# Retention-and-attention mix phase: output normalisation split into an early gain multiply and a later fused scale-and-residual add, plus a new q/k prefetch schedule in the attention phase

A Trainium2 kernel in raw Bass, reviewed for correctness before it was run.

## The reference

~~~python
import jax, jax.numpy as jnp
from jax import lax
import numpy as np
D_MODEL = 1024
BATCH = 1
SEQ = 2048
DEPTH = 1
MIX_WIDTH = D_MODEL
RET_HEADS = 8
RET_WIDTH = MIX_WIDTH // 2
RET_V_DIM = RET_WIDTH // RET_HEADS
RET_QK_DIM = RET_V_DIM // 2
RET_CHUNK = 128
RET_ROT_BASE = 10000.0
ATT_HEADS = 8
ATT_WIDTH = MIX_WIDTH - RET_WIDTH
ATT_HEAD_DIM = ATT_WIDTH // ATT_HEADS
DILATED_PATTERNS = ((128, 1), (512, 4), (2048, 16))
ATT_BLOCK = 128
ROPE_THETA = 500000.0
ROPE_DIM = ATT_HEAD_DIM // 4
D_FF = -(-8 * D_MODEL // (3 * 256)) * 256
RMS_EPS = 1e-6
GN_EPS = 1e-5
PROJ_SPLITS = (RET_HEADS * RET_QK_DIM, RET_HEADS * RET_QK_DIM, RET_WIDTH, RET_WIDTH,
               ATT_WIDTH, ATT_WIDTH, ATT_WIDTH)
PROJ_WIDTH = sum(PROJ_SPLITS)
kernel_name = 'hybrid_retention_dilated_attn_block'
def rms_norm(x, g):
    xf = x.astype(jnp.float32)
    y = xf * lax.rsqrt(jnp.mean(xf * xf, axis=-1, keepdims=True) + RMS_EPS)
    return (y * g.astype(jnp.float32)).astype(x.dtype)
def apply_rotary(x, pos, inv_freq):
    rot = 2 * inv_freq.shape[0]
    ang = pos.astype(jnp.float32)[:, :, None] * inv_freq[None, None, :]
    cos = jnp.cos(ang)[:, :, None, :]
    sin = jnp.sin(ang)[:, :, None, :]
    xr = x[..., :rot].astype(jnp.float32)
    x1, x2 = xr[..., :rot // 2], xr[..., rot // 2:]
    out = jnp.concatenate([x1 * cos - x2 * sin, x1 * sin + x2 * cos], axis=-1).astype(x.dtype)
    return jnp.concatenate([out, x[..., rot:]], axis=-1)
def retention_branch(q, k, v, g, pos):
    B, S, H, dk = q.shape
    dv = v.shape[-1]
    inv_freq = 1.0 / (RET_ROT_BASE ** jnp.linspace(0.0, 1.0, dk // 2, dtype=jnp.float32))
    q = apply_rotary(q, pos, inv_freq)
    k = apply_rotary(k, pos, inv_freq) * (dk ** -0.5)
    C = RET_CHUNK
    N = S // C
    log_g = jnp.log1p(-jnp.exp2(-5.0 - jnp.arange(H, dtype=jnp.float32)))
    idx = jnp.arange(C, dtype=jnp.float32)
    diff = idx[:, None] - idx[None, :]
    inner_decay = jnp.where(diff >= 0, jnp.exp(log_g[:, None, None] * jnp.maximum(diff, 0.0)), 0.0)
    q_decay = jnp.exp(log_g[:, None] * (idx + 1.0)[None, :])
    k_decay = jnp.exp(log_g[:, None] * (C - 1.0 - idx)[None, :])
    chunk_decay = jnp.exp(log_g * C)
    qc = q.reshape(B, N, C, H, dk)
    kc = k.reshape(B, N, C, H, dk)
    vc = v.reshape(B, N, C, H, dv)
    scores = jnp.einsum('bnchd,bnmhd->bnhcm', qc, kc) * inner_decay
    inner = jnp.einsum('bnhcm,bnmhe->bnche', scores, vc)
    kv = jnp.einsum('bnchd,hc,bnche->nbhde', kc, k_decay, vc)
    def step(state, kv_i):
        return chunk_decay[None, :, None, None] * state + kv_i, state
    _, prev_states = lax.scan(step, jnp.zeros((B, H, dk, dv), dtype=kv.dtype), kv)
    cross = jnp.einsum('bnchd,nbhde,hc->bnche', qc, prev_states, q_decay)
    out = (inner + cross).reshape(B, S, H, dv).astype(jnp.float32)
    mu = jnp.mean(out, axis=-1, keepdims=True)
    var = jnp.mean(jnp.square(out - mu), axis=-1, keepdims=True)
    out = ((out - mu) * lax.rsqrt(var + GN_EPS)).astype(v.dtype)
    return (out * jax.nn.silu(g)).reshape(B, S, H * dv)
def dilated_pattern(q, k, v, window, dilation):
    B, S, H, D = q.shape
    Lc = S // dilation
    wc = window // dilation
    nb = -(-Lc // ATT_BLOCK)
    Lp = nb * ATT_BLOCK
    def to_classes(t):
        return t.reshape(B, Lc, dilation, H, D).transpose(0, 2, 3, 1, 4)
    qc = jnp.pad(to_classes(q), ((0, 0), (0, 0), (0, 0), (0, Lp - Lc), (0, 0)))
    qb = qc.reshape(B, dilation, H, nb, ATT_BLOCK, D)
    kv_pad = ((0, 0), (0, 0), (0, 0), (ATT_BLOCK, Lp - Lc), (0, 0))
    kb = jnp.pad(to_classes(k), kv_pad).reshape(B, dilation, H, nb + 1, ATT_BLOCK, D)
    vb = jnp.pad(to_classes(v), kv_pad).reshape(B, dilation, H, nb + 1, ATT_BLOCK, D)
    kcat = jnp.concatenate([kb[:, :, :, :-1], kb[:, :, :, 1:]], axis=-2)
    vcat = jnp.concatenate([vb[:, :, :, :-1], vb[:, :, :, 1:]], axis=-2)
    s = jnp.einsum('brhnqd,brhnkd->brhnqk', qb, kcat).astype(jnp.float32) * (D ** -0.5)
    a = jnp.arange(ATT_BLOCK)
    kk = jnp.arange(2 * ATT_BLOCK)
    blk = jnp.arange(nb)
    dist = ATT_BLOCK + a[:, None] - kk[None, :]
    key_idx = blk[:, None] * ATT_BLOCK - ATT_BLOCK + kk[None, :]
    mask = ((dist >= 0) & (dist <= wc))[None, :, :] & (key_idx >= 0)[:, None, :]
    s = jnp.where(mask, s, -jnp.inf)
    m = jnp.max(s, axis=-1, keepdims=True)
    p = jnp.exp(s - m)
    den = jnp.sum(p, axis=-1)
    o = jnp.einsum('brhnqk,brhnkd->brhnqd', p.astype(v.dtype), vcat).astype(jnp.float32) / den[..., None]
    lse = m[..., 0] + jnp.log(den)
    o = o.reshape(B, dilation, H, Lp, D)[:, :, :, :Lc].transpose(0, 3, 1, 2, 4).reshape(B, S, H, D)
    lse = lse.reshape(B, dilation, H, Lp)[:, :, :, :Lc].transpose(0, 3, 1, 2).reshape(B, S, H)
    return o, lse
def dilated_attention_branch(q, k, v, pos):
    B, S, H, D = q.shape
    inv_freq = ROPE_THETA ** (-jnp.arange(0, ROPE_DIM, 2, dtype=jnp.float32) / ROPE_DIM)
    q = apply_rotary(q, pos, inv_freq)
    k = apply_rotary(k, pos, inv_freq)
    outs, lses = [], []
    for window, dilation in DILATED_PATTERNS:
        o, lse = dilated_pattern(q, k, v, window, dilation)
        outs.append(o)
        lses.append(lse)
    w = jax.nn.softmax(jnp.stack(lses, axis=0), axis=0)
    out = jnp.sum(w[..., None] * jnp.stack(outs, axis=0), axis=0)
    return out.astype(v.dtype).reshape(B, S, H * D)
def setup_inputs(seed: int = 0) -> dict:
    key = jax.random.key(seed)
    ks = jax.random.split(key, 12)
    def gain(k):
        return 1.0 + 0.05 * jax.random.normal(k, (DEPTH, D_MODEL), jnp.float32)
    x = jax.random.normal(ks[0], (BATCH, SEQ, D_MODEL), jnp.float32)
    offsets = jax.random.randint(ks[1], (BATCH, 1), 0, 4096, dtype=jnp.int32)
    positions = (jnp.arange(SEQ, dtype=jnp.int32)[None, :] + offsets).astype(jnp.int32)
    w_in = jax.random.normal(ks[2], (DEPTH, D_MODEL, PROJ_WIDTH), jnp.float32) * D_MODEL ** -0.5
    w_out = jax.random.normal(ks[3], (DEPTH, MIX_WIDTH, D_MODEL), jnp.float32) * MIX_WIDTH ** -0.5
    w_gate = jax.random.normal(ks[4], (DEPTH, D_MODEL, D_FF), jnp.float32) * D_MODEL ** -0.5
    w_up = jax.random.normal(ks[5], (DEPTH, D_MODEL, D_FF), jnp.float32) * D_MODEL ** -0.5
    w_down = jax.random.normal(ks[6], (DEPTH, D_FF, D_MODEL), jnp.float32) * D_FF ** -0.5
    return {'x': x, 'positions': positions, 'w_in': w_in, 'w_out': w_out,
            'g_pre_mix': gain(ks[7]), 'g_post_mix': gain(ks[8]),
            'g_pre_ffn': gain(ks[9]), 'g_post_ffn': gain(ks[10]),
            'w_gate': w_gate, 'w_up': w_up, 'w_down': w_down}
def reference(x, positions, w_in, w_out, g_pre_mix, g_post_mix, g_pre_ffn, g_post_ffn, w_gate, w_up, w_down):
    B, S, _ = x.shape
    split_idx = list(np.cumsum(PROJ_SPLITS)[:-1])
    for l in range(DEPTH):
        h = rms_norm(x, g_pre_mix[l])
        proj = h @ w_in[l]
        rq, rk, rv, rg, aq, ak, av = jnp.split(proj, split_idx, axis=-1)
        ret = retention_branch(rq.reshape(B, S, RET_HEADS, RET_QK_DIM),
                               rk.reshape(B, S, RET_HEADS, RET_QK_DIM),
                               rv.reshape(B, S, RET_HEADS, RET_V_DIM),
                               rg.reshape(B, S, RET_HEADS, RET_V_DIM), positions)
        att = dilated_attention_branch(aq.reshape(B, S, ATT_HEADS, ATT_HEAD_DIM),
                                       ak.reshape(B, S, ATT_HEADS, ATT_HEAD_DIM),
                                       av.reshape(B, S, ATT_HEADS, ATT_HEAD_DIM), positions)
        mix = jnp.concatenate([ret, att], axis=-1) @ w_out[l]
        x = x + rms_norm(mix, g_post_mix[l])
        h = rms_norm(x, g_pre_ffn[l])
        f = (jax.nn.silu(h @ w_gate[l]) * (h @ w_up[l])) @ w_down[l]
        x = x + rms_norm(f, g_post_ffn[l])
    return x
_drawn_inputs = setup_inputs
def setup_inputs(seed=0):
    import zlib
    import numpy as np
    out = dict(_drawn_inputs(seed))
    spreads = {}
    factors = {}
    for name, (base, spread) in spreads.items():
        noise = np.random.default_rng([zlib.crc32(name.encode()), seed]).standard_normal(out[name].shape)
        drawn = base * np.exp(spread * noise) if base else spread * noise
        out[name] = __import__('jax').numpy.asarray(drawn.astype(out[name].dtype))
    for name, factor in factors.items():
        out[name] = (out[name] * factor).astype(out[name].dtype)
    return out
~~~

## The kernel before

This version passed the check below.

Parts that the change does not touch are left out, as marked.

~~~python
import math
from contextlib import ExitStack
import concourse.bass as bass
from concourse import mybir
F32 = mybir.dt.float32
F32R = mybir.dt.float32r
I32 = mybir.dt.int32
ACT = mybir.ActivationFunctionType
ALU = mybir.AluOpType
AX = mybir.AxisListType
P = 128
SEQ = 2048
DM = 1024
KT = DM // P
CHUNKS = SEQ // P
GROUP = 512
GROUPS = SEQ // GROUP
RET_HEADS, RET_DK, RET_DV = 8, 32, 64
ATT_HEADS, ATT_D = 8, 64
RET_QK = RET_HEADS * RET_DK
WIDTH = RET_HEADS * RET_DV
PROJ = 2 * RET_QK + 5 * WIDTH
RQ, RK, RV, RG = 0, RET_QK, 2 * RET_QK, 2 * RET_QK + WIDTH
AQ = RG + WIDTH
AK, AV = AQ + WIDTH, AQ + 2 * WIDTH
ROPE = ATT_D // 4
D_FF = 2816
PATTERNS = (1, 4, 16)
RMS_EPS, GN_EPS = 1e-6, 1e-5
NEG = -1e30
AO_W = 2 * ATT_D + 4
class Mem:
# ... lines 33 to 35 left out
    def sb(self, name, shape, dt=F32, side="left"):
        return self.ctx.enter_context(self.nc.sbuf_tensor(f"{self.phase}_{name}", shape, dt, side=side))
    def ps(self, name, shape, dt=F32):
        return self.ctx.enter_context(self.nc.psum_tensor(f"{self.phase}_psum_{name}", shape, dt))
    def sem(self, name):
        self.given.append(self.nc.alloc_semaphore(f"{self.phase}_{name}"))
# ... lines 42 to 51 left out
SECTIONS = ((RG // 256, 1, "silu"), (RQ // 256, 2, "ret"), (AQ // 256, 4, "att"), (RG // 256 + 1, 1, "silu"))
QK_DMAS = 12
HALVES = (slice(0, GROUP), slice(GROUP, SEQ))
VALUE_LOADS = 3 * CHUNKS // 4
FRAME = 8192
FRAMES = 1664
AREA = FRAMES + 17 * FRAME
# ... lines 59 to 81 left out
def project(nc, D, first):
    pairs = sum(n for _, n, _ in SECTIONS)
    NR, NX, NS = 4, 2, 4
    C_ADDED = 2
    SWAP = {"ret": [(i + RET_DK // 2) % RET_DK for i in range(RET_DK)],
            "att": [(i + ROPE // 2) % ROPE if i < ROPE else i for i in range(32)]}
    with ExitStack() as ctx:
# ... lines 89 to 112 left out
        LATE = (QK_DMAS - 2, QK_DMAS - 1, 2 * QK_DMAS - 2, 2 * QK_DMAS - 1)
# ... lines 114 to 136 left out
        VALUES = 2 * CHUNKS
# ... lines 138 to 144 left out
        with nc.Block() as block:
# ... lines 146 to 249 left out
            def _(dve):
# ... lines 251 to 312 left out
                def shuffle(kind, pos, i):
# ... lines 314 to 317 left out
                    nc.vector.stream_shuffle(swap[:, i % 2, :], rows[:, i % NR, :], SWAP[kind]).then_inc(shuffled, 1)
                def add(pos, i):
                    q = 8 * (pos - ROT0) + i
                    dve.wait_ge(scaled, q + 1)
                    nc.vector.tensor_tensor(rows[:, i % NR, :], rows[:, i % NR, :], swap[:, i % 2, :], ALU.add).then_inc(added, 1)
                def lows(pos, i):
                    a = 8 * (pos - ATT0) + i
# ... lines 325 to 328 left out
                for kind, begin, end, shift in sections():
                    rotated = kind in ("ret", "att")
                    def body(pair, more=True):
                        pos = pair + shift
                        for s in range(2):
# ... lines 334 to 418 left out
            def _(act):
# ... lines 420 to 424 left out
                def square(c):
# ... lines 426 to 429 left out
                    if c >= NS:
                        act.wait_ge(meaned, c - NS + 1)
                    nc.scalar.activation(xn[:, c % 2, :], xin[:, c % NX, :], ACT.Square, accum_out=sumsq[:, x:x + 1]).then_inc(summed, 1)
                def high_v_w(i, ks):
                    for k in ks:
# ... lines 435 to 490 left out
            def _(pool):
                nc.gpsimd.memset(minus_half[:], -0.5).then_inc(half_set, 1)
                pool.wait_ge(half_set, 1)
                for c in range(CHUNKS):
                    x = c % NS
# ... lines 496 to 502 left out
                MAGIC = 1.5 * 2.0 ** 23
                pool.wait_ge(late_consts, 48)
                then(nc.gpsimd.memset(quarter[:], math.pi / 2))
                for n, (kind, c) in enumerate((("ret", 2), ("att", 0))):
# ... lines 507 to 521 left out
                for kind, begin, end, shift in sections():
# ... lines 523 to 526 left out
                    with pool.Fori(begin, end) as pair:
                        for i in range(8):
                            q = 8 * (pair + shift - ROT0) + i
                            t = slice(i % GROUPS * GROUP, (i % GROUPS + 1) * GROUP)
                            pool.wait_ge(shuffled, q + 1)
                            nc.gpsimd.tensor_tensor(swap[:, i % 2, :], swap[:, i % 2, :], sinT[:, t], ALU.mult).then_inc(scaled0, 1)
                            pool.wait_ge(scaled0, q + 1)
                            nc.gpsimd.tensor_tensor(rows[:, i % NR, :], rows[:, i % NR, :], cosT[:, t], ALU.mult).then_inc(scaled, 1)
    first["row_free"], first["rows_stored"] = row_free, 16 * ((VALUES + 8 * pairs) // NR) + 16
    return [sem for sem in m.given if sem not in row_free]
# ... lines 537 to 543 left out
def attention(nc, D, w_out, spent, first):
    blocks = attention_blocks()
    NB = len(blocks)
    NU = ATT_HEADS // 2
    ALL = NU * NB
    SCALE = ATT_D ** -0.5
    NS, AHEAD, TURNED = 3, 4, 3
    RING = 16
    OW = ATT_D + 1
    NEAR = CHUNKS
    with ExitStack() as ctx:
# ... lines 555 to 576 left out
        C_O = 2
        C_SCORED, C_PERMUTED = 1, 1
# ... lines 579 to 593 left out
            tile = first["near"][s][1][lower][h] if d == 1 else k_by4[:, lower, h]
            return tile[:, at - (P if before else 0):at + P]
        with nc.Block() as block:
            @block.sync
            def _(sp):
                def store(u, j):
                    p, t0, d, _ = blocks[j]
                    sp.wait_ge(o_copied, NB * u + j + 1 + C_O)
                    dst = D["att_out"][p, t0:t0 + d * (P - 1) + 1:d, :]
                    sp.dma_start(dst[:, bass.ds(u * AO_W, AO_W)], orow[:, j % RING, :]).then_inc(stored[j % RING], 16)
                def unit(u, s, more=True):
                    sp.wait_ge(permuted, BY_16 * u + C_PERMUTED)
                    sp.sem_inc(waited, 1)
                    sp.wait_ge(scored, NB * u + C_SCORED)
                    sp.sem_inc(waited, 1)
                    n = 0
                    for j in range(NB):
                        store(u, j)
                        if more and j % 7 in (0, 2, 4, 5) and n < 2 * QK_DMAS:
                            load_qk(sp, D, first, u + 1, 1 - s, n)
                            n += 1
                        if more and j and j % 4 == 0:
                            load_values(sp, D, first, u + 1, j // 4 - 1)
                        if not more and j % 10 == 2 and j < 40:
                            k = 2 * (j // 10)
                            sp.dma_start(w_out[:, k:k + 2], D["w_out"][k * P:(k + 2) * P].rearrange("(k p) n -> p k n", p=P)).then_inc(consts, 16)
                    if more:
                        load_values(sp, D, first, u + 1, VALUE_LOADS - 1)
                for r, free in enumerate(first["row_free"]):
                    sp.wait_ge(free, first["rows_stored"])
                with sp.Fori(0, NU // 2 - 1) as it:
                    unit(2 * it, 0)
                    unit(2 * it + 1, 1)
                unit(NU - 2, 0)
                unit(NU - 1, 1, more=False)
                for r in range(RING):
# ... lines 630 to 634 left out
            def _(pe):
                pe.sem_inc(scored, C_SCORED)
                def scores(n):
                    u, j = divmod(n, NB)
                    if j == 0:
                        pe.wait_ge(qk_first, 16 * QK_DMAS * u + 16 * QK_DMAS)
                    if j == GROUP // P:
                        pe.wait_ge(qk_rest, 16 * QK_DMAS * u + 16 * QK_DMAS)
                    if j == NEAR:
                        pe.wait_ge(permuted, BY_16 * u + BY_4 + C_PERMUTED)
# ... lines 645 to 738 left out
            def _(pool):
# ... lines 740 to 744 left out
                with pool.Fori(0, NU // 2) as it:
                    for s in range(2):
                        u = 2 * it + s
                        q_near, k_near = first["near"][s]
                        pool.wait_ge(qk_first, 16 * QK_DMAS * u + 16 * QK_DMAS)
                        pool.wait_ge(qk_rest, 16 * QK_DMAS * u + 16 * QK_DMAS)
                        pool.wait_ge(scored, NB * u + C_SCORED)
                        pool.sem_inc(waited, 1)
# ... lines 753 to 760 left out
WIDE = FRAMES + 22 * FRAME
MOVED = {0: 17, 1: 18, 2: 19, 3: 20, 17: 0, 18: 1, 19: 2, 20: 3}
def frame(n, offset=0):
    return FRAMES + MOVED.get(n, n) * FRAME + offset
NARROW = WIDE + 47104
def mix(nc, D, w_out, ident, bank, spent):
    NU = 2
    HU = RET_HEADS // NU
    SCALE = ATT_D ** -0.5
    QW = ATT_HEADS // 2 * AO_W
    ROOT = DM ** -0.5
# ... lines 772 to 803 left out
    hT = place("hT", [P, KT, P], WIDE + 34816)
    gain_mix = place("gain_mix", [P, DM], WIDE + 38912)
    gain_ffn = place("gain_ffn", [P, DM], WIDE + 43008)
    ssq = place("ssq", [P, 4], NARROW + 64)
    minus_half = place("minus_half", [P, RET_HEADS], NARROW + 96)
    tp = bank[:, 0:2, :].rearrange("p b (k q) -> p (b k) q", q=P)
    s_ps = bank[:, 2:4, :].rearrange("p u (h q) -> p u h q", q=P)
    o_ps = bank[:, 4, :].rearrange("p (h e) -> p h e", e=RET_DV)
    kv_ps = bank[:, 5, :].rearrange("p (u e) -> p u e", u=NU)
    y_ps = bank[:, 6:8, :]
    def values(s):
        return qkv[:, s, 4:8, :].rearrange("p k q -> p (k q)")
    names = ("waited consts w_split w_hi_split zeroed turned k_done q_ready q_dec_ready "
             "scored prob_done output kv_done kv_masked state_done squared var_sum var_done "
             "rooted ret_done maxed differed exped dens_done sum_done recip_done weighted parted parts_a att_done "
             "mix_turned gated hi_a hi_b lo_a lo_b y0_done y_done y_sq y_mean y_root y_scaled x1_done half_set x_sq x_mean x_root "
             "h2_done h_turned h_copied").split()
    S = {n: m.sem(n) for n in names}
    qkv_loaded, att_loaded = m.sems("qkv_loaded", 2), m.sems("att_loaded", 2)
    x_loaded = m.sems("x_loaded", 2)
    x1_stored, h_stored = m.sem("x1_stored"), m.sem("h_stored")
    late_consts = m.sem("late_consts")
    nc.clear_and_free_semaphores(spent)
    CONSTS = 4
    LAG_MIX, LAG_OUT, LAG_H = 1, 2, 3
    FIRST, LAST = LAG_H + 1, CHUNKS - 2
    def steps(eng, step, then=None):
        for c in range(FIRST):
            step(c, c % 2, lambda lag, c=c: 0 <= c - lag < CHUNKS)
        with eng.Fori(0, (LAST - FIRST) // 2) as it:
            for s in range(2):
                step(2 * it + (FIRST + s), s, lambda lag: True)
        for c in range(LAST, CHUNKS + LAG_H - 1):
            step(c, c % 2, lambda lag, c=c: 0 <= c - lag < CHUNKS)
            if then is not None:
                then(c)
    def later(d):
        return not isinstance(d, int) or d > 0
    def wait_loaded(eng, sem, c, s, each):
# ... lines 843 to 845 left out
            eng.wait_ge(sem, 8 * each * (c - s) + 16 * each)
    def store_x1(sp, d):
        sp.wait_ge(S["x1_done"], d + 1)
        sp.sem_inc(S["waited"], 1)
        sp.dma_start(D["x1"][bass.ts(d, P), :], x1[:]).then_inc(x1_stored, 16)
    def store_h(sp, d):
        sp.wait_ge(S["h_copied"], d + 1)
        sp.sem_inc(S["waited"], 1)
        sp.dma_start(D["h"][:, bass.ts(d, P)].rearrange("(k p) t -> p k t", p=P), hT[:]).then_inc(h_stored, 16)
    def turn_h(pe, d):
        pe.wait_ge(S["h2_done"], d + 1)
        pe.wait_ge(S["h_copied"], d)
        for i in range(KT):
            last = nc.tensor.transpose(tp[:, i, :], h2[:, i * P:(i + 1) * P], ident[:])
        last.then_inc(S["h_turned"], 1)
    def make_x1(dve, d, s):
        dve.wait_ge(S["y_sq"], 2 * d + 2)
        nc.vector.scalar_tensor_tensor(ssq[:, 1:2], ssq[:, 0:1], RMS_EPS, ssq[:, 1:2], ALU.add, ALU.add).then_inc(S["y_mean"], 1)
        dve.wait_ge(S["y_root"], d + 1)
        if later(d):
            dve.wait_ge(x1_stored, 16 * d)
            dve.wait_ge(S["h2_done"], d)
        for half in range(2):
            cols = slice(half * GROUP, (half + 1) * GROUP)
            nc.vector.scalar_tensor_tensor(x1[:, cols], y_ps[:, half, :], ssq[:, 1:2], gain_mix[:, cols],
                                           ALU.mult, ALU.mult).then_inc(S["y_scaled"], 1)
        dve.wait_ge(S["y_scaled"], 2 * d + 2)
        wait_loaded(dve, x_loaded[s], d, s, 1)
        nc.vector.tensor_tensor(x1[:], x1[:], xin[:, s], ALU.add).then_inc(S["x1_done"], 1)
    def make_h2(dve, d):
        dve.wait_ge(S["x_sq"], d + 1)
        nc.vector.tensor_scalar(ssq[:, 3:4], ssq[:, 2:3], RMS_EPS, None, ALU.add).then_inc(S["x_mean"], 1)
        dve.wait_ge(S["x_root"], d + 1)
        if later(d):
            dve.wait_ge(S["h_turned"], d)
        nc.vector.scalar_tensor_tensor(h2[:], x1[:], ssq[:, 3:4], gain_ffn[:], ALU.mult, ALU.mult).then_inc(S["h2_done"], 1)
    def square_y(act, d):
        act.wait_ge(S["y_done"], d + 1)
        nc.scalar.activation(row_squares[:, 0, GROUP:], y_ps[:, 1, :], ACT.Square, scale=ROOT,
                             accum_out=ssq[:, 1:2]).then_inc(S["y_sq"], 1)
    def square_x(act, d):
        act.wait_ge(S["x1_done"], d + 1)
        nc.scalar.activation(row_squares[:, 1, :], x1[:], ACT.Square, scale=ROOT, accum_out=ssq[:, 2:3]).then_inc(S["x_sq"], 1)
    def copy_h(act, d):
        act.wait_ge(S["h_turned"], d + 1)
# ... lines 891 to 893 left out
    def root_y(pool, d):
        pool.wait_ge(S["y_mean"], d + 1)
        nc.gpsimd.tensor_tensor(ssq[:, 1:2], ssq[:, 1:2], minus_half[:, 0:1], ALU.pow).then_inc(S["y_root"], 1)
    def root_x(pool, d):
        pool.wait_ge(S["x_mean"], d + 1)
        nc.gpsimd.tensor_tensor(ssq[:, 3:4], ssq[:, 3:4], minus_half[:, 0:1], ALU.pow).then_inc(S["x_root"], 1)
    def sync(sp, fed):
        def taken():
# ... lines 902 to 916 left out
        for tile, name in ((head_cols, "head_cols"), (chunk_decay, "chunk_decay")):
            sp.dma_start(tile[:], D[name]).then_inc(late_consts, 16)
        sp.dma_start(gain_mix[:], D["g_post_mix"].broadcast_to([P, DM])).then_inc(late_consts, 16)
        sp.dma_start(gain_ffn[:], D["g_pre_ffn"].broadcast_to([P, DM])).then_inc(late_consts, 16)
        def step(c, s, on):
            more = on(0) and (not isinstance(c, int) or c + 1 < CHUNKS)
# ... lines 923 to 931 left out
            if on(LAG_OUT):
                if isinstance(c, int) and c == LAG_OUT:
                    sp.wait_ge(S["w_split"], KT)
                sp.dma_start(xin[:, s], D["x"][bass.ts(c - LAG_OUT, P), :]).then_inc(x_loaded[s], 16)
            if more:
                if later(c):
                    sp.wait_ge(S["gated"], c)
                    taken()
                    sp.wait_ge(S["parted"], 3 * c)
# ... lines 941 to 945 left out
    def tensor(pe):
        def step(c, s, on):
            if on(0):
                wait_loaded(pe, qkv_loaded[s], c, s, 3)
                if later(c):
                    if on(LAG_H + 1):
                        pe.wait_ge(S["h_copied"], c - LAG_H)
                    elif on(LAG_MIX + 1):
                        pe.wait_ge(S["lo_b"], c - 1)
                    else:
                        pe.wait_ge(S["k_done"], c)
                for u in range(NU):
                    last = nc.tensor.transpose(tp[:, 4 + u, :], qkv[:, s, 2 + u, :], ident[:])
                last.then_inc(S["turned"], 1)
                for u in range(NU):
                    pe.wait_ge(S["q_ready"], 2 * c + u + 1)
                    if later(c):
                        pe.wait_ge(S["prob_done"], 2 * c + u - 1)
                    nc.tensor.matmul(s_ps[:, u], qkv[:, s, 2 + u, :], q_heads[:, u], start=True, stop=True).then_inc(S["scored"], 1)
            if on(LAG_OUT):
                d = c - LAG_OUT
                if isinstance(c, int) and d == 0:
                    pe.wait_ge(S["w_split"], KT)
                pe.wait_ge(S["lo_b"], d + 1)
                if later(d):
                    pe.wait_ge(S["y_scaled"], 2 * d - 1)
                out_half(0, s).then_inc(S["y0_done"], 1)
            if on(LAG_MIX):
                d = c - LAG_MIX
                pe.wait_ge(S["ret_done"], d + 1)
                pe.wait_ge(S["att_done"], d + 1)
                if on(0):
                    pe.wait_ge(S["k_done"], c + 1)
                else:
                    pe.wait_ge(S["h_copied"], c - LAG_H)
                for i in range(4):
                    nc.tensor.transpose(tp[:, i, :], ret[:, i * P:(i + 1) * P], ident[:])
                for i in range(4):
                    last = nc.tensor.transpose(tp[:, 4 + i, :], parts[:, 1 - s, 0, 2 * i:2 * i + 2, :], ident[:])
                last.then_inc(S["mix_turned"], 1)
            if on(0):
                first = not later(c)
# ... lines 988 to 1011 left out
                last.then_inc(S["kv_done"], 1)
            if on(LAG_H):
                d = c - LAG_H
                pe.wait_ge(S["h2_done"], d + 1)
                if on(LAG_MIX):
                    pe.wait_ge(S["gated"], c)
                    pe.wait_ge(S["lo_a"], c)
                else:
                    pe.wait_ge(S["h_copied"], d)
                for i in range(KT):
                    last = nc.tensor.transpose(tp[:, i, :], h2[:, i * P:(i + 1) * P], ident[:])
                last.then_inc(S["h_turned"], 1)
            if on(LAG_OUT):
                d = c - LAG_OUT
                if later(d):
                    pe.wait_ge(S["y_scaled"], 2 * d)
                out_half(1, s).then_inc(S["y_done"], 1)
        def out_half(half, s):
            n = 0
            for k in range(KT):
                for a, w in ((mT_hi, w_hi), (mT_hi, w_lo), (mT_lo, w_hi)):
                    last = nc.tensor.matmul(y_ps[:, half, :], a[s][:, k, :], w[:, k, half * GROUP:(half + 1) * GROUP],
                                            start=n == 0, stop=n == 3 * KT - 1)
                    n += 1
            return last
        steps(pe, step)
    def vector(dve, fed):
        nc.vector.memset(state[:, 0], 0.0).then_inc(S["zeroed"], 1)
        dve.wait_ge(S["consts"], 16 * CONSTS)
        def split_w(ks):
            for k in ks:
# ... lines 1043 to 1045 left out
        def step(c, s, on):
# ... lines 1047 to 1050 left out
            if on(LAG_MIX):
                d = c - LAG_MIX
                dve.wait_ge(S["rooted"], d + 1)
                if later(d):
                    dve.wait_ge(S["mix_turned"], d)
                r = stat[:, 3, :].unsqueeze(2).broadcast_to([P, RET_HEADS, RET_DV])
                nc.vector.tensor_tensor(ret[:].rearrange("p (h e) -> p h e", e=RET_DV), o_ps[:], r, ALU.mult).then_inc(S["ret_done"], 1)
            if on(0):
                a = att_in[:, s].rearrange("p a (u n) -> p a u n", n=AO_W)
# ... lines 1060 to 1071 left out
                if later(c):
                    dve.wait_ge(S["kv_done"], c)
                nc.vector.tensor_tensor(k_dec[:], tp[:, 4:6, :], k_decay[:], ALU.mult).then_inc(S["k_done"], 1)
                for u in range(NU):
                    dve.wait_ge(S["scored"], 2 * c + u + 1)
                    if later(c):
                        dve.wait_ge(S["output"], 2 * c + u - 1)
                    nc.vector.tensor_tensor(probT[:, u], s_ps[:, u], decay[:, u], ALU.mult).then_inc(S["prob_done"], 1)
                dve.wait_ge(S["exped"], c + 1)
                nc.vector.tensor_tensor(three(scaled_sum), three(weight), sums, ALU.mult).then_inc(S["dens_done"], 1)
                dve.wait_ge(S["dens_done"], c + 1)
                nc.vector.tensor_reduce(sum8[:], scaled_sum[:].rearrange("p a h -> p h a"), AX.X, ALU.add).then_inc(S["sum_done"], 1)
                dve.wait_ge(S["sum_done"], c + 1)
                nc.vector.reciprocal(sum8[:], sum8[:]).then_inc(S["recip_done"], 1)
                dve.wait_ge(S["recip_done"], c + 1)
                nc.vector.tensor_tensor(weight[:], weight[:], sum8[:].unsqueeze(1).broadcast_to([P, 3, 8]), ALU.mult).then_inc(S["weighted"], 1)
            if on(LAG_H):
                make_h2(dve, c - LAG_H)
            if on(LAG_MIX):
                d = c - LAG_MIX
                dve.wait_ge(S["mix_turned"], d + 1)
                if later(d):
                    dve.wait_ge(S["hi_a"], d)
                    dve.wait_ge(S["lo_a"], d)
                nc.vector.tensor_tensor(mixT[:], tp[:, 0:4, :], gate[:, 1 - s], ALU.mult).then_inc(S["gated"], 1)
                dve.wait_ge(S["hi_b"], d + 1)
                nc.vector.tensor_tensor(mT_lo[1 - s][:, 4:8, :], tp[:, 4:8, :], mT_hi[1 - s][:, 4:8, :].bitcast(F32),
                                        ALU.subtract).then_inc(S["lo_a"], 1)
                dve.wait_ge(S["hi_a"], d + 1)
                nc.vector.tensor_tensor(mT_lo[1 - s][:, 0:4, :], mixT[:], mT_hi[1 - s][:, 0:4, :].bitcast(F32),
                                        ALU.subtract).then_inc(S["lo_b"], 1)
            if on(0):
                if not later(c):
                    dve.wait_ge(late_consts, 64)
                dve.wait_ge(S["kv_done"], c + 1)
                cols = head_cols[:].unsqueeze(1).broadcast_to([P, NU, HU * RET_DV])
                nc.vector.tensor_tensor(kv[:], kv_ps[:], cols, ALU.mult).then_inc(S["kv_masked"], 1)
                dve.wait_ge(S["kv_masked"], c + 1)
                for u in range(NU):
                    nc.vector.scalar_tensor_tensor(state[:, 1 - s, u, :], state[:, s, u, :], chunk_decay[:, u:u + 1], kv[:, u, :],
                                                   ALU.mult, ALU.add).then_inc(S["state_done"], 1)
                dve.wait_ge(S["squared"], c + 1)
                nc.vector.tensor_reduce(stat[:, 2, :], squares[:], AX.X, ALU.add).then_inc(S["var_sum"], 1)
                dve.wait_ge(S["var_sum"], c + 1)
                nc.vector.tensor_scalar(stat[:, 2, :], stat[:, 2, :], 1.0 / RET_DV, GN_EPS, ALU.mult, ALU.add).then_inc(S["var_done"], 1)
            if isinstance(c, int) and c < 2:
                split_w(range(c * KT // 2, (c + 1) * KT // 2))
        steps(dve, step, lambda c: fed["sum_early"](dve, c))
    def scalar(act, fed):
        def step(c, s, on):
# ... lines 1122 to 1128 left out
            if on(LAG_OUT):
                d = c - LAG_OUT
                act.wait_ge(S["y0_done"], d + 1)
                if later(d):
                    act.wait_ge(S["y_mean"], d)
                nc.scalar.activation(row_squares[:, 0, 0:GROUP], y_ps[:, 0, :], ACT.Square, scale=ROOT,
                                     accum_out=ssq[:, 0:1]).then_inc(S["y_sq"], 1)
            if on(LAG_MIX):
                d = c - LAG_MIX
                act.wait_ge(S["mix_turned"], d + 1)
                if not isinstance(c, int) or d > 1:
                    act.wait_ge(S["y_done"], d - 1)
                nc.scalar.activation(mT_hi[1 - s][:, 4:8, :], tp[:, 4:8, :], ACT.Copy).then_inc(S["hi_b"], 1)
                act.wait_ge(S["gated"], d + 1)
                nc.scalar.activation(mT_hi[1 - s][:, 0:4, :], mixT[:], ACT.Copy).then_inc(S["hi_a"], 1)
            if on(0):
                act.wait_ge(S["output"], 2 * c + 2)
# ... lines 1146 to 1154 left out
    def gpsimd(pool):
        nc.gpsimd.memset(minus_half[:], -0.5).then_inc(S["half_set"], 1)
        pool.wait_ge(S["half_set"], 1)
        pool.wait_ge(S["consts"], 16 * CONSTS)
        def queries(c, s):
# ... lines 1160 to 1162 left out
            for u in range(NU):
                q = qkv[:, s, u, :].unsqueeze(1).broadcast_to([P, HU, P])
                rows = head_rows[:].unsqueeze(2).broadcast_to([P, HU, P])
                nc.gpsimd.tensor_tensor(q_heads[:, u], q, rows, ALU.mult).then_inc(S["q_ready"], 1)
            nc.gpsimd.tensor_tensor(q_dec[:], qkv[:, s, 0:NU, :], q_decay[:], ALU.mult).then_inc(S["q_dec_ready"], 1)
        def step(c, s, on):
            if on(LAG_H):
# ... lines 1170 to 1176 left out
            if on(0):
                pool.wait_ge(S["weighted"], c + 1)
                if not isinstance(c, int) or c > 1:
                    pool.wait_ge(S["mix_turned"], c - 1)
                for p in range(3):
                    four = lambda t: t.rearrange("p (u h) d -> p u h d", h=2)
# ... lines 1183 to 1185 left out
                    nc.gpsimd.tensor_tensor(four(parts[:, s, p]), part, w,
                                            ALU.mult).then_inc(S["parted"], 1)
                pool.wait_ge(S["parted"], 3 * c + 2)
                nc.gpsimd.tensor_tensor(parts[:, s, 0], parts[:, s, 0], parts[:, s, 1], ALU.add).then_inc(S["parts_a"], 1)
                pool.wait_ge(S["parts_a"], c + 1)
                pool.wait_ge(S["parted"], 3 * c + 3)
                nc.gpsimd.tensor_tensor(parts[:, s, 0], parts[:, s, 0], parts[:, s, 2], ALU.add).then_inc(S["att_done"], 1)
                if not isinstance(c, int) or c + 1 < CHUNKS:
                    queries(c + 1, 1 - s)
# ... lines 1195 to 1200 left out
def ffn(nc, D, bank, mixed):
    PW = 2 * P
    PARTS = D_FF // PW
    HALVES = 2
    HALF = SEQ // HALVES
    KH = KT // 2
    BLOCKS = 2 * PARTS
    ALL = HALVES * BLOCKS
    FT = D_FF // P
    ROUNDS = SEQ // GROUP
    UC = GROUP // P
    LAST = (2, 2, 2, 4)
    NP = 7
    P1, P2, P6, P5, P7, P4, P3 = range(NP)
    C11, C12, C21, C22 = range(4)
    TURN = {C11: 1, C22: 2, C21: 3, C12: 4}
    ROOT = DM ** -0.5
    m = Mem(nc, None, "ff")
    S = mixed["sems"]
    def place(name, shape, at, dt=F32):
        return nc.alloc_sbuf_tensor_at(f"ff_{name}", shape, dt, offset=at)
    LO_AT, HI_AT = (3, 16, 20, 17, 14, 13, 0), (19, 21, 4, 5, 6, 7, 8)
# ... lines 1223 to 1236 left out
    DOWN_AT = [frame(18), frame(1), WIDE + 28672] + [frame(n) for n in LO_AT + HI_AT] + [WIDE, WIDE + 8192, WIDE + 16384] + [frame(2), frame(9)]
# ... lines 1238 to 1247 left out
    X, Y, Z = ([bank[:, n, :] for n in two] for two in ((2, 5), (3, 0), (4, 1)))
    ORDER = (6, 7, 2, 3, 4, 5, 0, 1)
    half_set, waited = m.sem("half_set"), m.sem("waited")
    b_loaded = m.sems("b_loaded", 4)
    summed, diff_done = m.sem("summed"), m.sem("diff_done")
# ... lines 1253 to 1308 left out
    def sync(sp):
# ... lines 1310 to 1324 left out
        def load_x1(n):
            if n >= 2:
                sp.wait_ge(out_done, n - 1)
            sp.dma_start(x1[n % 2][:], D["x1"][bass.ts(n, P), :]).then_inc(x1_loaded[n % 2], 16)
        def store_out(n):
            sp.wait_ge(out_done, n + 1)
# ... lines 1331 to 1370 left out
        mixed["store_x1"](sp, CHUNKS - 1)
        sp.wait_ge(S["x_sq"], CHUNKS)
        load_raw(sp, "w_up", 0, 1)
        mixed["store_h"](sp, CHUNKS - 1)
        sp.wait_ge(mixed["h_stored"], 16 * CHUNKS)
        sp.wait_ge(mixed["x1_stored"], 16 * CHUNKS)
        for half in range(HALVES):
            at = half * PARTS
# ... lines 1379 to 1419 left out
    def tensor(pe):
# ... lines 1421 to 1433 left out
        def turn(n, s, first, last):
            J = (n - s) // 2 if isinstance(n, int) else None
# ... lines 1436 to 1526 left out
    def round_early(act, c):
# ... lines 1528 to 1532 left out
        elif c == CHUNKS + 1:
            act.wait_ge(S["lo_b"], CHUNKS)
            high_b(act, P2, 0)
            for i in (P6, P5, P7):
                high(act, i, 0, 0)
    def scalar(act):
        def high_a(n, c):
            act.wait_ge(mul_done, 2 * n + TURN[c])
            if started(n):
                act.wait_ge(stored[c], 16 * n)
            nc.scalar.activation(a_hi[:, c, :], up[:, c, :], ACT.Copy).then_inc(a_hi_done, 1)
        def silu(n, c, of):
            nc.scalar.activation(gated[:, c, :], of, ACT.Silu).then_inc(silu_done, 1)
        def snap(i, s):
            nc.scalar.activation(taken[:, i, :], X[s], ACT.Copy).then_inc(snapped, 1)
        def begin(half):
            if half == 0:
                mixed["square_y"](act, CHUNKS - 1)
                high_b(act, P6, 0)
        def first_turn():
            act.wait_ge(done[P1], 1)
            act.wait_ge(S["y_scaled"], 2 * CHUNKS)
            snap(0, 0)
            high_b(act, P5, 0)
            mixed["square_x"](act, CHUNKS - 1)
            act.wait_ge(done[P6], 1)
            act.wait_ge(S["h2_done"], CHUNKS)
            snap(1, 0)
            high(act, P1, 1, 1)
            mixed["copy_h"](act, CHUNKS - 1)
            high_b(act, P7, 0)
            high_b(act, P4, 0)
            high(act, P4, 0, 0)
            act.wait_ge(done[P2], 1)
            high(act, P2, 1, 1)
            act.wait_ge(c11_done, 1)
            silu(0, C11, gated[:, C11, :])
# ... lines 1570 to 1660 left out
        for n in range(CHUNKS):
            for half in range(2):
# ... lines 1663 to 1667 left out
                nc.scalar.activation(squares[:], bank[:, ORDER[(2 * n + half) % 8], :], ACT.Square, scale=ROOT,
                                     accum_out=ssq[:, n % 2, half:half + 1]).then_inc(squared, 1)
    def gpsimd(pool):
        nc.gpsimd.memset(minus_half[:], -0.5).then_inc(half_set, 1)
        mixed["root_y"](pool, CHUNKS - 1)
        mixed["root_x"](pool, CHUNKS - 1)
        pool.wait_ge(half_set, 1)
        for n in range(CHUNKS):
            pool.wait_ge(meaned, n + 1)
            nc.gpsimd.tensor_tensor(ssq[:, n % 2, 1:2], ssq[:, n % 2, 1:2], minus_half[:], ALU.pow).then_inc(rooted, 1)
    def low(dve, i, n, s):
        dve.wait_ge(w_hi_done[i], n + 1)
# ... lines 1680 to 1684 left out
    def add_weights(dve, n, s):
        old = {i: weight(i, s) for i in range(NP)}
        dve.wait_ge(raw_loaded[s], 8 * (n - s) + 16)
        nc.vector.tensor_tensor(old[P5], old[P7], old[P4], ALU.add).then_inc(sums_done, 1)
        dve.wait_ge(sums_done, 4 * n + 1)
        nc.vector.tensor_tensor(old[P7], old[P1], old[P7], ALU.subtract).then_inc(sums_done, 1)
# ... lines 1691 to 1711 left out
    def sum_early(dve, c):
# ... lines 1713 to 1716 left out
        elif c == CHUNKS + 1:
            low_b(dve, P1, 0)
            dve.wait_ge(S["y_done"], CHUNKS - 1)
            third_sum(dve, 0)
            low(dve, P2, 0, 0)
# ... lines 1722 to 1725 left out
    def vector(dve):
# ... lines 1727 to 1729 left out
        def merge(n, s, c):
# ... lines 1731 to 1736 left out
            to = (gated, up)[s][:, c, :]
            nc.vector.tensor_tensor(to, taken[:, i, :], of[s], ALU.add).then_inc(counted, 1)
            if s:
                dve.wait_ge(counted, n + 1)
                dve.wait_ge(silu_done, 2 * (n - 1) + TURN[c])
                nc.vector.tensor_tensor(to, to, gated[:, c, :], ALU.mult).then_inc(mul_done, 1)
        def direct(n):
            dve.wait_ge(done[P4], n + 1)
            dve.wait_ge(silu_done, 2 * (n - 1) + TURN[C21])
            if started(n - 1):
                dve.wait_ge(stored[C21], 16 * (n - 1))
            nc.vector.tensor_tensor(up[:, C21, :], X[1], gated[:, C21, :], ALU.mult).then_inc(mul_done, 1)
        def begin(half):
            if half == 0:
                mixed["make_x1"](dve, CHUNKS - 1, 1)
                low_b(dve, P6, 0)
        def first_turn():
# ... lines 1754 to 1759 left out
            dve.wait_ge(S["h_turned"], CHUNKS)
            dve.wait_ge(mixed["x1_stored"], 16 * CHUNKS)
            merge(0, 0, C11)
            low_b(dve, P7, 0)
# ... lines 1764 to 1837 left out
        for n in range(CHUNKS):
            dve.wait_ge(squared, 2 * n + 2)
            nc.vector.scalar_tensor_tensor(ssq[:, n % 2, 1:2], ssq[:, n % 2, 0:1], RMS_EPS, ssq[:, n % 2, 1:2],
                                           ALU.add, ALU.add).then_inc(meaned, 1)
            dve.wait_ge(rooted, n + 1)
            if n == 0:
# ... lines 1844 to 1846 left out
            for half in range(2):
                cols = slice(half * GROUP, (half + 1) * GROUP)
                nc.vector.scalar_tensor_tensor(total[:, n % 2, cols], bank[:, ORDER[(2 * n + half) % 8], :], ssq[:, n % 2, 1:2],
                                               gain[:, cols], ALU.mult, ALU.mult).then_inc(scaled, 1)
            dve.wait_ge(scaled, 2 * n + 2)
            dve.wait_ge(x1_loaded[n % 2], 16 * (n // 2) + 16)
# ... lines 1853 to 1855 left out
INPUTS = ["x", "positions", "w_in", "w_out", "g_pre_mix", "g_post_mix", "g_pre_ffn", "g_post_ffn",
          "w_gate", "w_up", "w_down"]
def tensors(nc, aps, given=()):
    D = {"x": aps["in_x"][0], "positions": aps["in_positions"]}
# ... lines 1860 to 1868 left out
    for n, shape in (("projT", (PROJ, SEQ)), ("att_out", (3, SEQ, ATT_HEADS // 2 * AO_W)), ("v_att", (SEQ, WIDTH)), ("v_ret", (SEQ, WIDTH)), ("x1", (SEQ, DM)), ("h", (DM, SEQ)),
# ... lines 1870 to 1872 left out
        else:
            D[n] = nc.dram_tensor(n, shape, F32, kind="Internal").ap()
    for n in ("rot_hi", "rot_lo"):
        D[n] = aps[n] if n in aps else nc.dram_tensor(n, (2 * WIDTH, SEQ), F32, kind="Internal").ap()
    return D
def build(nc, aps):
    D = tensors(nc, aps)
    with ExitStack() as ctx:
        with ExitStack() as right:
            m = Mem(nc, ctx, "at")
            first = {"ctx": right, "ident": m.sb("ident", [P, P])}
            for name, n in (("small", 88), ("mask", 2 * P)):
                first[name] = right.enter_context(nc.sbuf_tensor(name, [P, n], F32, side="right"))
# ... lines 1886 to 1914 left out
def constants():
# ... lines 1916 to 1921 left out
    att[:ROPE, 0] = np.tile(f, 2)
    att[:ROPE, 1] = np.repeat([-1.0, 1.0], ROPE // 2)
    f = np.float32(1.0) / np.float32(10000.0) ** np.linspace(0, 1, RET_DK // 2, dtype=np.float32)
    ret = np.stack([np.tile(f, 2), np.repeat([-1.0, 1.0], RET_DK // 2)], 1).astype(np.float32)
    c["rotation"] = np.concatenate([np.tile(att, (P // ATT_D, 1)), np.tile(ret, (P // RET_DK, 1))], 1)
# ... lines 1927 to 1938 left out
def kernel(**inputs):
# ... lines 1940 to 1945 left out
    aps = {n: nc.dram_tensor(n, a.shape, mybir.dt.from_np(a.dtype), kind="ExternalInput").ap() for n, a in arrays.items()}
    aps["out"] = nc.dram_tensor("out", (1, SEQ, DM), F32, kind="ExternalOutput").ap()
# ... lines 1948 to 1951 left out
~~~

## The change

The change takes work off the chain that ends in `x1`. Each half of the mix output is multiplied by `gain_mix` as soon as its matmuls finish, while ScalarE is still forming the sums of squares. Once the root is known, one fused instruction applies it and adds the residual, and TensorE may refill a bank when both the lift and the square of that half are done. In attention, the first half of the next unit's q/k is fetched early, two loads per block over six blocks, and the rest is spread over later blocks.

~~~diff
--- before.py
+++ after.py
@@ -605,14 +605,14 @@
                     sp.wait_ge(permuted, BY_16 * u + C_PERMUTED)
                     sp.sem_inc(waited, 1)
                     sp.wait_ge(scored, NB * u + C_SCORED)
                     sp.sem_inc(waited, 1)
-                    n = 0
                     for j in range(NB):
                         store(u, j)
-                        if more and j % 7 in (0, 2, 4, 5) and n < 2 * QK_DMAS:
-                            load_qk(sp, D, first, u + 1, 1 - s, n)
-                            n += 1
+                        if more:
+                            for n in range(2 * QK_DMAS):
+                                if (n // 2 if n < QK_DMAS else QK_DMAS // 2 + 5 * (n - QK_DMAS) // 2) == j:
+                                    load_qk(sp, D, first, u + 1, 1 - s, n)
                         if more and j and j % 4 == 0:
                             load_values(sp, D, first, u + 1, j // 4 - 1)
                         if not more and j % 10 == 2 and j < 40:
                             k = 2 * (j // 10)
@@ -815,9 +815,9 @@
         return qkv[:, s, 4:8, :].rearrange("p k q -> p (k q)")
     names = ("waited consts w_split w_hi_split zeroed turned k_done q_ready q_dec_ready "
              "scored prob_done output kv_done kv_masked state_done squared var_sum var_done "
              "rooted ret_done maxed differed exped dens_done sum_done recip_done weighted parted parts_a att_done "
-             "mix_turned gated hi_a hi_b lo_a lo_b y0_done y_done y_sq y_mean y_root y_scaled x1_done half_set x_sq x_mean x_root "
+             "mix_turned gated hi_a hi_b lo_a lo_b y0_done y_done y_sq y_mean y_root y_lifted x1_done half_set x_sq x_mean x_root "
              "h2_done h_turned h_copied").split()
     S = {n: m.sem(n) for n in names}
     qkv_loaded, att_loaded = m.sems("qkv_loaded", 2), m.sems("att_loaded", 2)
     x_loaded = m.sems("x_loaded", 2)
@@ -857,22 +857,26 @@
         pe.wait_ge(S["h_copied"], d)
         for i in range(KT):
             last = nc.tensor.transpose(tp[:, i, :], h2[:, i * P:(i + 1) * P], ident[:])
         last.then_inc(S["h_turned"], 1)
+    def lift_y(dve, d, half):
+        if half:
+            dve.wait_ge(S["y_done"], d + 1)
+        else:
+            dve.wait_ge(S["y0_done"], d + 1)
+            if later(d):
+                dve.wait_ge(x1_stored, 16 * d)
+                dve.wait_ge(S["h2_done"], d)
+        cols = slice(half * GROUP, (half + 1) * GROUP)
+        nc.vector.tensor_tensor(x1[:, cols], y_ps[:, half, :], gain_mix[:, cols], ALU.mult).then_inc(S["y_lifted"], 1)
     def make_x1(dve, d, s):
+        lift_y(dve, d, 1)
         dve.wait_ge(S["y_sq"], 2 * d + 2)
         nc.vector.scalar_tensor_tensor(ssq[:, 1:2], ssq[:, 0:1], RMS_EPS, ssq[:, 1:2], ALU.add, ALU.add).then_inc(S["y_mean"], 1)
         dve.wait_ge(S["y_root"], d + 1)
-        if later(d):
-            dve.wait_ge(x1_stored, 16 * d)
-            dve.wait_ge(S["h2_done"], d)
-        for half in range(2):
-            cols = slice(half * GROUP, (half + 1) * GROUP)
-            nc.vector.scalar_tensor_tensor(x1[:, cols], y_ps[:, half, :], ssq[:, 1:2], gain_mix[:, cols],
-                                           ALU.mult, ALU.mult).then_inc(S["y_scaled"], 1)
-        dve.wait_ge(S["y_scaled"], 2 * d + 2)
+        dve.wait_ge(S["y_lifted"], 2 * d + 2)
         wait_loaded(dve, x_loaded[s], d, s, 1)
-        nc.vector.tensor_tensor(x1[:], x1[:], xin[:, s], ALU.add).then_inc(S["x1_done"], 1)
+        nc.vector.scalar_tensor_tensor(x1[:], x1[:], ssq[:, 1:2], xin[:, s], ALU.mult, ALU.add).then_inc(S["x1_done"], 1)
     def make_h2(dve, d):
         dve.wait_ge(S["x_sq"], d + 1)
         nc.vector.tensor_scalar(ssq[:, 3:4], ssq[:, 2:3], RMS_EPS, None, ALU.add).then_inc(S["x_mean"], 1)
         dve.wait_ge(S["x_root"], d + 1)
@@ -967,9 +971,10 @@
                 if isinstance(c, int) and d == 0:
                     pe.wait_ge(S["w_split"], KT)
                 pe.wait_ge(S["lo_b"], d + 1)
                 if later(d):
-                    pe.wait_ge(S["y_scaled"], 2 * d - 1)
+                    pe.wait_ge(S["y_lifted"], 2 * d - 1)
+                    pe.wait_ge(S["y_sq"], 2 * d - 1)
                 out_half(0, s).then_inc(S["y0_done"], 1)
             if on(LAG_MIX):
                 d = c - LAG_MIX
                 pe.wait_ge(S["ret_done"], d + 1)
@@ -1023,9 +1028,10 @@
                 last.then_inc(S["h_turned"], 1)
             if on(LAG_OUT):
                 d = c - LAG_OUT
                 if later(d):
-                    pe.wait_ge(S["y_scaled"], 2 * d)
+                    pe.wait_ge(S["y_lifted"], 2 * d)
+                    pe.wait_ge(S["y_sq"], 2 * d)
                 out_half(1, s).then_inc(S["y_done"], 1)
         def out_half(half, s):
             n = 0
             for k in range(KT):
@@ -1099,8 +1105,12 @@
                                         ALU.subtract).then_inc(S["lo_a"], 1)
                 dve.wait_ge(S["hi_a"], d + 1)
                 nc.vector.tensor_tensor(mT_lo[1 - s][:, 0:4, :], mixT[:], mT_hi[1 - s][:, 0:4, :].bitcast(F32),
                                         ALU.subtract).then_inc(S["lo_b"], 1)
+            if on(LAG_OUT):
+                if isinstance(c, int) and c == LAG_OUT:
+                    dve.wait_ge(late_consts, 64)
+                lift_y(dve, c - LAG_OUT, 0)
             if on(0):
                 if not later(c):
                     dve.wait_ge(late_consts, 64)
                 dve.wait_ge(S["kv_done"], c + 1)
@@ -1550,9 +1560,9 @@
                 mixed["square_y"](act, CHUNKS - 1)
                 high_b(act, P6, 0)
         def first_turn():
             act.wait_ge(done[P1], 1)
-            act.wait_ge(S["y_scaled"], 2 * CHUNKS)
+            act.wait_ge(S["y_lifted"], 2 * CHUNKS)
             snap(0, 0)
             high_b(act, P5, 0)
             mixed["square_x"](act, CHUNKS - 1)
             act.wait_ge(done[P6], 1)
~~~

## The check

The check is the build for the chip, then a run in the instruction-level simulator with its race detector on. The run must end, and the outputs must be finite and agree with the reference within bounds. The ways it can end:

A. it passes
B. a data race: two accesses to the same memory (SBUF, PSUM or DRAM) that nothing orders, a PSUM bank conflict among them
C. a semaphore race: a wait that different increments can meet, or an increment or clear that is not ordered with a wait and can change what the wait sees
D. deadlock or hang: instructions wait on each other for ever, whether the build finds the cycle, the simulator stops, or the run times out
E. NaN or inf turns up in an output or on the way
F. wrong values: finite, but they differ from the reference by more than the check allows
G. a read of memory that was never written or still holds another tile's data, or an access out of bounds
H. the build refuses the kernel: no space, an operand or instruction that the hardware rules do not allow, or a check of the builder such as low-precision accumulation
I. the chip stops the program with an error

## The review, before the run

**q/k prefetch.** For `n` of 0 to 11, `n // 2` gives blocks 0 to 5. For 12 to 23 the formula gives 6, 8, 11, 13, 16, 18, 21, 23, 26, 28, 31, 33. All 24 loads issue once, in order, below `NB` = 48.
- Slot `1 - s` was last used by unit u-1. The `permuted` and `scored` waits at the head of `unit` cover that.
- Assuming loads 12 and up feed `qk_rest`, they start after `store(u, 6)`. TensorE has by then passed its `qk_rest` wait at block 4, so unit u's increments are complete before unit u+1 adds any.
- GpSimd's `qk_rest` wait may come later, but its threshold is already met. `qk_first` had the same shape before. Safe.

**Counts.** `y_lifted` is 2d+1 after half 0 and 2d+2 after half 1, because `make_x1(d)` runs one step after `lift_y(d, 0)`. `y_sq` follows the same sequence on ScalarE.
- TensorE's waits of 2d-1 and 2d name the previous chunk's half in both semaphores, so refilling a bank is ordered after both readers.
- Each semaphore has one incrementing engine. Safe.

**`x1`, one buffer.** `lift_y(d, 0)` now writes it a step earlier. It waits `x1_stored` at 16d and `h2_done` at d, and the latter implies `x_sq`. Store, square and h2 of chunk d-1 are all finished. Half 1 follows in DVE order. The fused add waits `y_lifted` at 2d+2. Safe.

**`ssq[:, 1:2]`.** It is now read by the fused add, which `y_lifted` does not cover. The next writer is `square_y(d+1)`. ScalarE has run `square_x(d)` before that, and it waits `x1_done` at d+1. Safe.

**`xin`, `gain_mix`.** `xin` is still released by `x1_done`. `y_lifted` at `2 * CHUNKS` still marks the last `gain_mix` read before `snap(0, 0)`.

**Deadlock.** DVE now waits mid-step c for the store of chunk c-3. That chunk's `x1_done` came at the start of the same DVE step. SP's visible waits there, `gated` and `parted`, need nothing after the lift. The exact place of `store_x1` is not shown, which leaves a small risk.

**Operands and numerics.** Each lift has one PSUM input. (y·g)·r + x differs from the old form only in rounding.

**PSUM banks 6 and 7: least trust.** Previously DVE read `y_ps` only after `y_root`, hence after both squares. Now two engines read one bank on the same signal:
- ScalarE `square_y(d)`: `act.wait_ge(S["y_done"], d + 1)`, then Square of `y_ps[:, 1, :]`.
- DVE `lift_y(d, 1)`: `dve.wait_ge(S["y_done"], d + 1)`, then a multiply reading `y_ps[:, half, :]`.

The `y_sq` wait stands after this lift in `make_x1`, so nothing orders the pair. Both can start as soon as the 24th matmul ends, on bank 7, over all partitions, for every chunk.

Half 0 is mostly protected. Before the lift, DVE waits `hi_b` and `hi_a` of the same step, and ScalarE issues those after its half-0 Square. At c = 17 `on(LAG_MIX)` is false, so `lift_y(15, 0)` and the Square of bank 6 share only `y0_done`.

The Trainium skill's PSUM page says that two different engines on one bank and quadrant at once collide, ScalarE and VectorE reads included, and that colliding reads return wrong data. The values are not racing in the ordinary sense, since neither access writes. The outcome therefore turns on whether the detector counts two readers as a bank conflict. Nothing visible in the old code relies on two engines reading one bank unordered: `lo_a` waits `hi_b`, and `ret` waits `rooted`. Moving each lift behind the matching `y_sq` count would close it.

Chances: A 37, B 49, C 3, D 4, E 1, F 2, G 1, H 2, I 1.

Forecast: B

## The result

The version failed with a data race.

~~~text
PsumBankConflict: PSUM bank conflict (core 0): Activation READ(fin_psum_bank) and the earlier DVE READ(fin_psum_bank) both use PSUM bank 7, partitions 0-31, and nothing orders them: the earlier instruction is DVE instruction #1181 and engine Activation is only synchronized with DVE instructions through #1172. Two engines may not access one 2048-byte PSUM bank within the same 32-partition quadrant at the same time, reads included and whether or not their bytes overlap (here partitions 0-127 on DVE and 0-127 on Activation): the bank is one single-ported RAM per partition and the hardware does not arbitrate. On trn2 the NEFF runs to completion and NRT reports TRAINIUM_NC_ERROR_TYPE_PSUM_COLLISION (NRT_EXEC_COMPLETED_WITH_ERR, code 1004), a colliding read can return corrupted data and a colliding Activation or DVE write is mostly dropped; measured for every pairing of a PE write, an Activation read or write and a DVE read or write in one block, clean across quadrants and across banks. Order the two with a semaphore wait, or put them on different banks. (neuron-cc's scheduler fences such pairs, in a pass concourse does not run; Tile serializes the accesses to each PSUM bank.)
Prior Instruction I-14885 : DVE TensorTensor wait:S[mx_y_done]>=1 out=[dt.float32@w_out_3149_set+4608:[[8192, 128], [1, 512]]] in=[dt.float32@fin_psum_bank_set+3584:[[4096, 128], [1, 512]], dt.float32@mx_gain_mix_9304_set+512:[[1024, 128], [1, 512]]] op=AluOpType.mult  update:S[mx_y_lifted]++1
Current Instruction I-16232 : ACT Activation wait:S[mx_y_done]>=1 out=[dt.float32@w_out_3149_set+2560:[[8192, 128], [1, 512]], dt.float32@mx_ssq_9306_set+1:[[4, 128], [1, 1]]] in=[dt.float32@fin_psum_bank_set+3584:[[4096, 128], [1, 512]], 0, 0.03125, 0] func=ActivationFunctionType.Square  update:S[mx_y_sq]++1
~~~

## The repair

A later version passed the same check. Against the failing version:

~~~diff
--- before.py
+++ after.py
@@ -853,31 +853,28 @@
         sp.sem_inc(S["waited"], 1)
         sp.dma_start(D["h"][:, bass.ts(d, P)].rearrange("(k p) t -> p k t", p=P), hT[:]).then_inc(h_stored, 16)
     def turn_h(pe, d):
         pe.wait_ge(S["h2_done"], d + 1)
         pe.wait_ge(S["h_copied"], d)
         for i in range(KT):
             last = nc.tensor.transpose(tp[:, i, :], h2[:, i * P:(i + 1) * P], ident[:])
         last.then_inc(S["h_turned"], 1)
     def lift_y(dve, d, half):
-        if half:
-            dve.wait_ge(S["y_done"], d + 1)
-        else:
-            dve.wait_ge(S["y0_done"], d + 1)
-            if later(d):
-                dve.wait_ge(x1_stored, 16 * d)
-                dve.wait_ge(S["h2_done"], d)
+        dve.wait_ge(S["y_sq"], 2 * d + 1 + half)
+        if half == 0 and later(d):
+            dve.wait_ge(x1_stored, 16 * d)
+            dve.wait_ge(S["h2_done"], d)
         cols = slice(half * GROUP, (half + 1) * GROUP)
         nc.vector.tensor_tensor(x1[:, cols], y_ps[:, half, :], gain_mix[:, cols], ALU.mult).then_inc(S["y_lifted"], 1)
     def make_x1(dve, d, s):
-        lift_y(dve, d, 1)
         dve.wait_ge(S["y_sq"], 2 * d + 2)
         nc.vector.scalar_tensor_tensor(ssq[:, 1:2], ssq[:, 0:1], RMS_EPS, ssq[:, 1:2], ALU.add, ALU.add).then_inc(S["y_mean"], 1)
+        lift_y(dve, d, 1)
         dve.wait_ge(S["y_root"], d + 1)
         dve.wait_ge(S["y_lifted"], 2 * d + 2)
         wait_loaded(dve, x_loaded[s], d, s, 1)
         nc.vector.scalar_tensor_tensor(x1[:], x1[:], ssq[:, 1:2], xin[:, s], ALU.mult, ALU.add).then_inc(S["x1_done"], 1)
     def make_h2(dve, d):
         dve.wait_ge(S["x_sq"], d + 1)
         nc.vector.tensor_scalar(ssq[:, 3:4], ssq[:, 2:3], RMS_EPS, None, ALU.add).then_inc(S["x_mean"], 1)
         dve.wait_ge(S["x_root"], d + 1)
         if later(d):
@@ -967,19 +964,18 @@
                         pe.wait_ge(S["prob_done"], 2 * c + u - 1)
                     nc.tensor.matmul(s_ps[:, u], qkv[:, s, 2 + u, :], q_heads[:, u], start=True, stop=True).then_inc(S["scored"], 1)
             if on(LAG_OUT):
                 d = c - LAG_OUT
                 if isinstance(c, int) and d == 0:
                     pe.wait_ge(S["w_split"], KT)
                 pe.wait_ge(S["lo_b"], d + 1)
                 if later(d):
                     pe.wait_ge(S["y_lifted"], 2 * d - 1)
-                    pe.wait_ge(S["y_sq"], 2 * d - 1)
                 out_half(0, s).then_inc(S["y0_done"], 1)
             if on(LAG_MIX):
                 d = c - LAG_MIX
                 pe.wait_ge(S["ret_done"], d + 1)
                 pe.wait_ge(S["att_done"], d + 1)
                 if on(0):
                     pe.wait_ge(S["k_done"], c + 1)
                 else:
                     pe.wait_ge(S["h_copied"], c - LAG_H)
@@ -1024,19 +1020,18 @@
                 else:
                     pe.wait_ge(S["h_copied"], d)
                 for i in range(KT):
                     last = nc.tensor.transpose(tp[:, i, :], h2[:, i * P:(i + 1) * P], ident[:])
                 last.then_inc(S["h_turned"], 1)
             if on(LAG_OUT):
                 d = c - LAG_OUT
                 if later(d):
                     pe.wait_ge(S["y_lifted"], 2 * d)
-                    pe.wait_ge(S["y_sq"], 2 * d)
                 out_half(1, s).then_inc(S["y_done"], 1)
         def out_half(half, s):
             n = 0
             for k in range(KT):
                 for a, w in ((mT_hi, w_hi), (mT_hi, w_lo), (mT_lo, w_hi)):
                     last = nc.tensor.matmul(y_ps[:, half, :], a[s][:, k, :], w[:, k, half * GROUP:(half + 1) * GROUP],
                                             start=n == 0, stop=n == 3 * KT - 1)
                     n += 1
             return last
~~~

## Which parts matter

Each of these was run through the same check:

- only the part of the repair at lines 862 to 868 (from `if half:`) of the failing version: passed the check
- only the part of the repair at lines 872 to 875 (from `lift_y(dve, d, 1)`) of the failing version: failed with a data race ("PsumBankConflict: PSUM bank conflict (core 0): DVE READ(fin_psum_bank) and the earlier Activation READ(fin_psum_bank) both use PSUM bank 6, partitions 0-31, and nothing orders them: the earlier instruction is Activation instruction #973 and engine DVE is only synchronized with Activation instructions through #972. Two engines may not access one 2048-byte PSUM bank within the same 32-partition quadrant at the same time, reads included and whether or not their bytes overlap (here partitions 0-127 on Activation and 0-127 on DVE): the bank is one single-port")
- only the part of the repair at lines 976 to 976 (from `pe.wait_ge(S["y_sq"], 2 * d - 1)`) of the failing version: failed with a data race, as before
- only the part of the repair at lines 1033 to 1033 (from `pe.wait_ge(S["y_sq"], 2 * d)`) of the failing version: failed with a data race, as before

## Why

**The fault.** `y_ps = bank[:, 6:8, :]`, so half 1 of the output is PSUM bank 7. In the failing version two engines read that bank on the same signal and nothing else:

- ScalarE, in `square_y`: `act.wait_ge(S["y_done"], d + 1)`, then a Square of `y_ps[:, 1, :]`.
- VectorE, in `lift_y(dve, d, 1)`: `dve.wait_ge(S["y_done"], d + 1)`, then a multiply that reads `y_ps[:, half, :]`.

`make_x1` calls `lift_y(dve, d, 1)` before `dve.wait_ge(S["y_sq"], 2 * d + 2)`, so the wait that would order the pair comes too late. Before the change, VectorE read `y_ps` only after `y_root`. That needs `y_mean`, which VectorE issued after waiting for both squares.

**The message.** Both instructions print `wait:S[mx_y_done]>=1`. The threshold is `d + 1`, so this is chunk d = 0. The multiply writes a 512-wide row slice and raises `mx_y_lifted`. The activation is the Square, with scale 0.03125 and its accumulator in `ssq` column 1. The detector sees ScalarE synchronised with VectorE only through #1172, while the multiply is #1181.

**Why half 1 is reported first.** Half 0 (bank 6) has the same fault in `lift_y`, with `y0_done`. In most steps another wait hides it. VectorE waits `hi_a` before the lift, and in the same step ScalarE issues `hi_a` after its half-0 Square. At c = 17, `on(LAG_MIX)` is false because 17 - 1 = 16 is not below 16, so that cover is gone.

**The repair.** The first part makes the lift wait `dve.wait_ge(S["y_sq"], 2 * d + 1 + half)`. `y_sq` reaches 2d+1 after the half-0 Square of chunk d and 2d+2 after the half-1 Square. Each multiply therefore starts after the other reader has finished with the bank. The old `y_done` and `y0_done` waits can go, since each Square waits for them itself. This part alone passed. It is a cure, because it orders the two accesses.

The second part moves `lift_y(dve, d, 1)` below the `y_mean` instruction and so behind `y_sq` at 2d+2. Alone it removes the bank 7 conflict and exposes the one on bank 6. That run failed there, with ScalarE the earlier reader. With the first part in place it is only a scheduling choice: it lets GpSimd start on the root while the lift runs.

The last two parts drop TensorE's waits on `y_sq`, and each alone failed as before. They have nothing to do with the fault. They become redundant once the lift waits for `y_sq`: `y_lifted` at 2d-1 is the half-0 lift of chunk d-1, which itself waited `y_sq` at 2d-1, and likewise for 2d. In the failing version the lift's own waits did not imply the Square. Other waits on TensorE's path, such as `lo_b` and `h2_done`, may have covered it there, and the runs do not test this.

The repair keeps the failing version's q/k prefetch schedule and passes, so the schedule is not involved.

**Not settled.** The bank 6 message is cut short and names no chunk. That it comes from c = 17 fits the code but is not shown. How many chunks conflict on bank 7 is not shown either, since the check stops at the first.

## On a chip

Yes, when the two reads overlap in time. The Trainium skill's PSUM page reports that ScalarE and VectorE reads of one bank and quadrant at once raise `PSUM_COLLISION` (status 1004) and mostly return wrong data, which here could spoil the lifted row, the sum of squares or both. This version was not run on a chip.

## The review in hindsight

The review forecast B and named the right pair. The deciding step was to list, for banks 6 and 7, what each reader waits for: "Now two engines read one bank on the same signal". It then noted that "The `y_sq` wait stands after this lift in `make_x1`".

It also worked out that bank 6 is covered except at c = 17. The run with only the second part of the repair did fail on bank 6, which agrees with that, though the message names no chunk. Its remedy, "Moving each lift behind the matching `y_sq` count", is the part that passed by itself.

Its "for every chunk" follows from the waits shown, which have the same form for each d, but the run shows the conflict for d = 0 only. The 37 left on A rested on doubt whether two reads count. The PSUM page it cited already answered that for the chip, so only the checker's rule was open.

## What to carry to other kernels

When a change lets a second engine read a PSUM bank earlier, check that the two readers are ordered with each other, not only with the matmul that filled the bank. Two reads of one bank and quadrant by ScalarE and VectorE at the same time conflict even though neither writes. If both wait for the same producer semaphore, check whether one also waits for the other's completion count. Check each half or bank and the last steps of the loop separately, because an unrelated wait may cover one bank in most trips and not in the tail.
